# A change to a kernel

A Trainium2 kernel in raw Bass. Each change is traced through the code before it is run; then its result is given, and at the end why.

## The inputs

From the reference program:

~~~python
D_MODEL = 1024
BATCH = 1
SEQ = 128
DEPTH = 2
DEC_BATCH = 1
DEC_SEQ = 512
PAST_LEN = 256
GRID_W = 64
HEAD_DIM = 64
W_A = D_MODEL // 4
W_B = D_MODEL // 2
W_C = D_MODEL - W_A - W_B
H_A = W_A // HEAD_DIM
HD_A = HEAD_DIM
RWKV_DECAY_LORA = 64
RWKV_ICLR_LORA = 64
RWKV_GATE_LORA = 128
DECAY_SCALE = 0.606531
H_B = W_B // HEAD_DIM
DV = HEAD_DIM
DK = HEAD_DIM // 2
ROPE_PAIRS = DK // 4
ROPE_BASE = 10000.0
Q_BLOCK = 128
LRU_BW = HEAD_DIM
LRU_BLOCKS = W_C // LRU_BW
CONV_W = 4
CONV_LEFT = 2
LRU_C = 8.0
PEER_HEADS = 8
PEER_N_KEYS = 128
PEER_TOPK = 16
PEER_DQ = 256
N_EXPERTS = PEER_N_KEYS ** 2
PEER_BLOCK = 128
D_IN = 3 * W_A + 3 * W_B + 2 * W_C
SPLIT_POINTS = (W_A, 2 * W_A, 3 * W_A, 3 * W_A + W_B, 3 * W_A + 2 * W_B, 3 * W_A + 3 * W_B, 3 * W_A + 3 * W_B + W_C)
RMS_EPS = 1e-6
GN_EPS = 64e-5
kernel_name = 'hybrid_diffusion_rwkv7_diffattn_rglru_peer_step'
~~~

The reference program's inputs, by name, type and shape:

~~~text
x_prompt: float32 [1, 128, 1024]
x_sample: float32 [1, 512, 1024]
c: float32 [1, 1024]
cache_k: float32 [1, 2, 8, 256, 64]
cache_v: float32 [1, 2, 8, 256, 64]
state_rwkv: float32 [1, 2, 2, 4, 64, 64]
state_lru: float32 [1, 2, 2, 256]
c_ctx: float32 [1024]
mod_w: float32 [2, 1024, 6144]
mod_b: float32 [2, 6144]
norm1_g: float32 [2, 1024]
norm2_g: float32 [2, 1024]
w_in: float32 [2, 1024, 2816]
w_out: float32 [2, 1024, 1024]
rwkv_w0: float32 [2, 2, 256]
rwkv_wA: float32 [2, 2, 1024, 64]
rwkv_wB: float32 [2, 2, 64, 256]
rwkv_a0: float32 [2, 2, 256]
rwkv_aA: float32 [2, 2, 1024, 64]
rwkv_aB: float32 [2, 2, 64, 256]
rwkv_gA: float32 [2, 1024, 128]
rwkv_gB: float32 [2, 128, 256]
rwkv_kk: float32 [2, 256]
rwkv_ka: float32 [2, 256]
rwkv_rk: float32 [2, 4, 64]
rwkv_ln_g: float32 [2, 256]
diff_lq1: float32 [2, 32]
diff_lk1: float32 [2, 32]
diff_lq2: float32 [2, 32]
diff_lk2: float32 [2, 32]
diff_subln_g: float32 [2, 64]
lru_conv_w: float32 [2, 4, 256]
lru_conv_b: float32 [2, 256]
lru_wa: float32 [2, 2, 4, 64, 64]
lru_ba: float32 [2, 2, 256]
lru_wx: float32 [2, 2, 4, 64, 64]
lru_bx: float32 [2, 2, 256]
lru_lambda: float32 [2, 2, 256]
peer_wq: float32 [2, 1024, 2048]
peer_keys: float32 [2, 8, 2, 128, 128]
peer_u: float32 [2, 16384, 1024]
peer_v: float32 [2, 16384, 1024]
final_norm_g: float32 [1024]
~~~

## The kernel

This version passes the check below. Parts that the changes do not touch are left out, as marked.

~~~python
from contextlib import ExitStack
import numpy as np
import concourse.bass as bass
from concourse import mybir
F32 = mybir.dt.float32
U32 = mybir.dt.uint32
F32R = mybir.dt.float32r
BF16 = mybir.dt.bfloat16
ALU = mybir.AluOpType
ACT = mybir.ActivationFunctionType
AX = mybir.AxisListType
P = 128
D = 1024
DEPTH = 2
NS = 512
NPR = 128
NT = NS + NPR
TILES = NT // P
PAST = 256
GRID_W = 64
KC = D // P
HD = 64
# ... lines 23 to 26 left out
DK = 32
CC = 2
DECAY_SCALE = 0.606531
CH = 64
PH = 8
TOPK = 16
NKEY = 128
# ... lines 34 to 42 left out
CI = {}
# ... lines 44 to 48 left out
NKEEP = 4 * P
VI = {}
# ... lines 51 to 57 stand in the diff
class Counter:
    def __init__(self, eng, sem):
        self.eng, self.sem, self.n = eng, sem, 0
    def did(self, inst):
        inst.then_inc(self.sem, 1)
        self.n += 1
    def wait(self):
        self.eng.wait_ge(self.sem, self.n)
    def then(self, inst):
        self.did(inst)
        self.wait()
class Program:
    def __init__(self, nc, ctx, dram):
        self.nc, self.ctx, self.dram = nc, ctx, dram
        self.sems = []
        self.n = 0
    def sem(self, name):
        s = self.phase.enter_context(self.nc.semaphore(name))
# ... lines 76 to 88 stand in the diff
                        b += 1
                    pool.sem_clear(range(a, b))
        self.phase.close()
    def sb(self, st, name, shape, dt=F32):
        self.n += 1
        return st.enter_context(self.nc.sbuf_tensor(f"{name}_{self.n}", shape, dt))
def load_stage(g, l):
    nc, d = g.nc, g.dram
    loaded, done, ex = g.sem("vectors_loaded"), g.sem("lambda_steps"), g.sem("lambda_exps")
    sp, lam_exp = g.sem("softplus_steps"), g.sem("lru_lambda_exp")
    vec = g.vec
    def v(name, a=0, b=None):
        at, w = VI[name]
        return vec[:, at + a:at + (w if b is None else b)]
    g.v = v
    with nc.Block() as block:
        @block.sync
        def _(sync):
            sync.dma_start(vec[:, :], d["vecs"][l]).then_inc(loaded, 16)
        @block.vector
        def _(ve):
            c = Counter(ve, done)
            ve.wait_ge(loaded, 16)
            lq = v("lq").rearrange("p (a k) -> p a k", a=4)
# ... lines 113 to 117 left out
            c.then(ve.tensor_tensor(g.lam[:, 0:1], g.lam[:, 0:1], v("laminit"), ALU.add))
            c.then(ve.tensor_scalar(g.lam[:, 1:2], g.lam[:, 0:1], -1.0, None, ALU.mult))
            c.then(ve.tensor_scalar(g.lam[:, 2:3], v("laminit"), -1.0, 1.0, ALU.mult, ALU.add))
# ... lines 121 to 125 left out
        def _(act):
            c = Counter(act, sp)
            act.wait_ge(loaded, 16)
            act.wait_ge(done, 4)
            nc.scalar.activation(g.tiny[:, 2:4], g.tiny[:, 0:2], ACT.Exp).then_inc(ex, 1)
            nc.scalar.activation(g.nsp2[:, :], v("lam"), ACT.Exp, scale=-1.0).then_inc(lam_exp, 1)
            act.wait_ge(lam_exp, 1)
            c.did(nc.scalar.activation(g.nsp[:, :], g.nsp2[:, :], ACT.Ln, bias=1.0))
def split3(pe, out, lhs, rhs, start=True, stop=True):
    pe.matmul(out, lhs[1], rhs[0], start=start, stop=False)
    pe.matmul(out, lhs[0], rhs[1], start=False, stop=False)
    return pe.matmul(out, lhs[0], rhs[0], start=False, stop=stop)
def halves(ap):
    return ap.rearrange("p (h n) -> p h n", n=H2)
def gemm(g, name, weights, n_out, R, SR, rhs, take, source, prefetch=None):
# ... lines 141 to 144 left out
        before = source(st)
        raw = g.sb(st, f"{name}_raw", [P, R, KC, P])
        hi = g.sb(st, f"{name}_hi", [P, SR, KC, P], F32R)
        lo = g.sb(st, f"{name}_lo", [P, SR, KC, P], F32R)
        @block.sync
        def _(sync):
            sync.sem_inc(w_lo, R)
            if prefetch is not None:
                prefetch(sync)
            with sync.Fori(0, n_out // R) as i:
                for j in range(R):
                    sync.wait_ge(w_lo, i * R + (j + 1))
                    sync.dma_start(raw[:, j, :, :], weights(i * R + j)).then_inc(w_in[j], 16)
# ... lines 158 to 181 left out
            def column(i, j):
                pe.wait_ge(w_lo, i * R + (j + 1 + R))
                pe.wait_ge(taken, i * R + (j + 1))
                for h in range(2):
                    for kc in range(KC):
                        mm = chunk(j, h, kc)
                mm.then_inc(ready, 1)
# ... lines 189 to 204 left out
            def low(i, j):
                i, j = i + j // R, j % R
                ve.wait_ge(w_hi, i * R + (j + 1))
                s = j % SR
                ve.tensor_tensor(lo[:, s, :, :], raw[:, j, :, :], hi[:, s, :, :].bitcast(F32), ALU.subtract).then_inc(w_lo, 1)
            def turn(i, last):
                for j in range(R):
                    ve.wait_ge(ready, i * R + (j + 1 + SR))
                    take(ve, i * R + j, g.ps[:, 2 * j:2 * j + 2, 0:H2]).then_inc(taken, 1)
                    if not (last and j + SR >= R):
                        low(i, j + SR)
# ... lines 216 to 228 left out
    def __init__(self, g, st, weights, out, n):
        self.g, self.weights, self.out, self.n = g, weights, out, n
        self.ring = g.sb(st, "mod_ring", [P, 2, KC, MP])
        self.rows = g.sb(st, "mod_rows", [P, 2, MP])
        self.w_in = [g.sem(f"mod_w_loaded{i}") for i in range(2)]
        self.summed, self.row, self.turned, self.taken = (g.sem(f"mod_{x}") for x in ("summed", "row_taken", "transposed", "columns_taken"))
# ... lines 235 to 243 left out
        for kc in range(KC):
# ... lines 245 to 248 left out
    def turn(self, pe, i):
        pe.wait_ge(self.row, i + 1)
        if i >= 1:
            pe.wait_ge(self.taken, i)
        for c in range(MP // P):
            mm = pe.matmul(self.g.ps[:, 7, 2 * c:2 * c + 2], self.rows[:, i % 2, c * P:(c + 1) * P], self.g.groups[:, :],
                           start=True, stop=True)
        mm.then_inc(self.turned, 1)
# ... lines 257 to 277 left out
    loaded, silu, padded, grouped = (g.sem(f"cond_{x}") for x in ("loaded", "silu", "padded", "groups_ready"))
# ... lines 279 to 281 left out
        def _(sync):
            sync.dma_start(g.keep[:, :], d["consts"][:, 0:NKEEP]).then_inc(loaded, 16)
            sync.dma_start(g.cond[:, :, :], d["cond"]).then_inc(loaded, 16)
            mod.load(sync, range(DEPTH * NEARLY))
            sync.dma_start(g.xT[:, :, :], d["x"]).then_inc(loaded, 16)
            sync.wait_ge(loaded, 48)
        @block.vector
        def _(ve):
            ve.memset(g.scond[:, :, :], 0.0).then_inc(padded, 1)
            ve.wait_ge(loaded, 32)
            ve.tensor_reduce(g.groups[:, :], g.ident.rearrange("p (j m) -> p m j", m=MG)[:, 0:2, :], AX.X, ALU.add).then_inc(grouped, 1)
        @block.scalar
        def _(act):
            act.wait_ge(loaded, 32)
            act.wait_ge(padded, 1)
            nc.scalar.activation(g.scond[:, :, 0:2], g.cond[:, :, :], ACT.Silu).then_inc(silu, 1)
            for i in range(DEPTH * NEARLY + 1):
                mod.on_scalar(act, i)
        @block.tensor
        def _(pe):
            pe.wait_ge(silu, 1)
            pe.wait_ge(grouped, 1)
            for i in range(DEPTH * NEARLY + 1):
                mod.on_tensor(pe, i)
def mod_shifts(g, c, products, first, n, norm):
    v, ve = g.v, c.eng
# ... lines 308 to 313 left out
    steps = g.sem("mod_steps")
    with g.nc.Block() as block:
        @block.vector
        def _(ve):
            mod_shifts(g, Counter(ve, steps), g.modE[:, bass.ds(l * 2 * KC, 2 * KC), :], 0, 2 * KC, (0, "n1", 1))
def norm_programs(g, st, name, out, gain, shift, low=None):
    nc = g.nc
    sq_ready, sum_ready, r_ready, steps = (g.sem(f"{name}_{x}") for x in ("squared", "summed", "root", "steps"))
# ... lines 322 to 327 left out
        for kc in range(KC):
# ... lines 329 to 336 left out
        for kc in range(KC):
# ... lines 338 to 346 left out
        for kc in range(KC):
# ... lines 348 to 359 left out
        for kc in range(KC):
# ... lines 361 to 371 left out
    high, low = g.sem(f"{name}_high"), g.sem(f"{name}_low")
    def highs(act, chunks):
        for kc in chunks:
            nc.scalar.activation(hi[:, kc, :], src[:, kc, :], ACT.Copy).then_inc(high, 1)
    def lows(ve, chunks):
        for kc in chunks:
            ve.wait_ge(high, kc + 1)
            ve.tensor_tensor(lo[:, kc, :], src[:, kc, :], hi[:, kc, :].bitcast(F32), ALU.subtract).then_inc(low, 1)
    first, rest = range(KC // 2), range(KC // 2, KC)
# ... lines 381 to 393 left out
        hi = g.sb(st, "wvh", [P, 2, KC, VP], F32R)
        lo = g.sb(st, "wvl", [P, 2, KC, VP], F32R)
        @block.sync
        def _(sync):
            for c in range(NP):
                if c:
                    sync.wait_ge(w_lo, c)
                sync.dma_start(raw[:, :, :], d["w_v"][l, :, :, c * VP:(c + 1) * VP]).then_inc(w_in, 16)
        @block.scalar
        def _(act):
            for c in range(NP):
                act.wait_ge(w_in, 16 * (c + 1))
                if c >= 2:
                    act.wait_ge(ready, TILES * (c - 1))
                nc.scalar.activation(hi[:, c % 2, :, :], raw[:, :, :], ACT.Copy).then_inc(w_hi, 1)
# ... lines 409 to 422 left out
            def low(c):
                ve.wait_ge(w_hi, c + 1)
                ve.tensor_tensor(lo[:, c % 2, :, :], raw[:, :, :], hi[:, c % 2, :, :].bitcast(F32), ALU.subtract).then_inc(w_lo, 1)
# ... lines 426 to 436 left out
    loaded, out_done = g.sem("rope_consts_loaded"), g.sem("cache_stored")
# ... lines 438 to 443 left out
        at = CI["cos"][0]
# ... lines 445 to 456 left out
        def _(pe):
            pe.wait_ge(loaded, 64)
            for c in range(8):
                if c >= 2:
                    pe.wait_ge(sind, c - 1)
                pe.matmul(g.ps[:, c % 2, :], perm[:, :], g.proj[:, Q0 + c, 0:NS], start=True, stop=True).then_inc(rot, 1)
        @block.gpsimd
        def _(pool):
            pool.wait_ge(loaded, 64)
            for c in range(8):
                if c >= 2:
                    pool.wait_ge(added, c - 1)
                pool.tensor_tensor(tmp[:, 0, c % 2, :], g.proj[:, Q0 + c, 0:NS], cs[:, 0, :], ALU.mult).then_inc(cosd, 1)
# ... lines 470 to 480 left out
def head_sums(g, pe, src, ready, done, n_chunks=CA, first_bank=0):
# ... lines 482 to 488 left out
    sq, sums, steps, logs, roots = (g.sem(f"subln_{x}") for x in ("squared", "summed", "steps", "logs", "roots"))
# ... lines 490 to 502 left out
        def _(pe):
            head_sums(g, pe, lambda c: s[:, c, :], sq, sums, n_chunks=CB)
# ... lines 505 to 517 left out
    steps, agates, scans, out_st, gel = (g.sem(f"lru_{x}") for x in ("steps", "a_steps", "scans", "stored", "gelu"))
# ... lines 519 to 531 left out
        last = g.sb(st, "last", [P, 2, CC])
        @block.gpsimd
        def _(pool):
            pool.memset(w[:, :, :, :, :], 0.0).then_inc(zero, 1)
# ... lines 536 to 642 left out
    loaded, first, zs, z_tk = (g.sem(f"rwkv_{x}") for x in ("lora_loaded", "lora_in", "lora_summed", "lora_taken"))
# ... lines 644 to 655 left out
        def _(sync):
            sync.dma_start(wb[:, :, :], d["rwkv_B"][l]).then_inc(loaded, 16)
            sync.dma_start(gb[:, :], d["rwkv_gB"][l]).then_inc(loaded, 16)
            sync.dma_start(sc[:, :, :], d["consts"][:, CI["scanF"][0]:CI["scanF"][0] + 2 * NT]).then_inc(loaded, 16)
# ... lines 660 to 770 left out
def mix_stage(g, l, keep):
# ... lines 772 to 774 left out
    loaded, zeroed, stored, own, final = (g.sem(f"scan_{x}") for x in ("loaded", "zeroed", "stored", "steps", "final_states"))
    local, tok_ready, tok_taken = (g.sem(x) for x in ("local_outputs", "token_products", "token_products_taken"))
    s_ready, m_ready, e_done, r_ready, scaled = (
        g.sem(x) for x in ("scores_ready", "row_max_ready", "exps_ready", "weights_ready", "second_scaled"))
    comb, t_ready = g.sem("probs_combined"), g.sem("probs_transposed")
    pt_ready, o_ready, o_taken = g.sem("probsT_ready"), g.sem("attn_out_ready"), g.sem("attn_out_taken")
    A, B, C, W, S = 0, 1, 2, 3, 4
    OUT = CA * P
    with ExitStack() as st, nc.Block() as block:
        mask = g.sb(st, "mask", [P, 2, 2 * CH])
        low = g.sb(st, "low", [P, 3, CH])
# ... lines 786 to 800 left out
        sm = g.sb(st, "sm", [P, 2, 4])
# ... lines 802 to 1017 left out
        def _(ve):
            o = Counter(ve, own)
            def take(step, dr, name, products):
# ... lines 1021 to 1044 left out
                else:
# ... lines 1046 to 1052 left out
                    else:
# ... lines 1054 to 1056 left out
                        for c in range(CA):
                            last = ve.scalar_tensor_tensor(sz[:, dr, c, :], szt[:, c, :], pc[:, dr, c, ch:ch + 1],
# ... lines 1059 to 1061 left out
                        if i == 1:
                            out = g.outT[:, 0:CA, t * P:(t + 1) * P]
                            ve.wait_ge(local, products)
                            for bank in (A, B):
                                o.wait()
                                last = ve.tensor_tensor(out, out, g.ps[:, bank, OUT:OUT + CA * P].rearrange("p (c n) -> p c n", c=CA),
# ... lines 1068 to 1113 left out
def rwkv_finish(g, keep):
    nc, v = g.nc, g.v
    ar, gt, pc = keep
    sb_, ss, steps, sq, roots = (g.sem(f"rwkv_out_{x}") for x in ("bonus_in", "summed", "steps", "squared", "roots"))
    taken, logs = g.sem("rwkv_out_taken"), g.sem("rwkv_out_logs")
    with ExitStack() as st, nc.Block() as block:
# ... lines 1120 to 1146 left out
        def _(ve):
            k = Counter(ve, steps)
            flat = lambda n: g.flat[:, 1024 * (n % 4):1024 * (n % 4) + NT]
# ... lines 1150 to 1166 left out
def residual_take(g, part):
    def take(ve, oc, sums):
        for a, b in ((0, H2), (H2, NS), (NS, NT)):
            c, h = int(a >= NS), a // H2
            x = g.xT[:, bass.ds(oc, 1), a:b]
            i = ve.scalar_tensor_tensor(x, sums[:, h:h + 1, a - h * H2:b - h * H2], g.modT[:, bass.ds(part * KC + oc, 1), c], x,
                                        ALU.mult, ALU.add)
# ... lines 1174 to 1187 stand in the diff
    def load(self, sync, n, slot, first=False):
        if not first:
            sync.wait_ge(self.u_lo, n - 1)
        sync.dma_start(self.u[:, slot, :, :], self.g.dram["peer_u"][self.l, n]).then_inc(self.u_in[slot], 16)
    def u_high(self, act, n, slot, times, first=False):
        act.wait_ge(self.u_in[slot], times * 16)
        if not first:
            act.wait_ge(self.h_ready, n - 1)
        self.g.nc.scalar.activation(self.u2[0][:, slot, :, :], self.u[:, slot, :, :], ACT.Copy).then_inc(self.u_hi, 1)
    def u_low(self, ve, n, slot):
# ... lines 1198 to 1217 stand in the diff
        self.gelu(act, n, slot).then_inc(self.h_taken, 1)
# ... lines 1219 to 1225 stand in the diff
    lists = g.sem("sel_lists_done")
    NC = 2 * PH
    TAIL = P - TOPK // 2
    with ExitStack() as st, nc.Block() as block:
# ... lines 1230 to 1238 left out
        hi = g.sb(st, "hi", [P, 2, PH, TOPK], U32)
# ... lines 1240 to 1243 left out
        res = g.sb(st, "res", [P, 3, PH, TOPK])
        sm = g.sb(st, "sm", [P, 2, PH])
# ... lines 1246 to 1248 left out
        def _(sync):
            for n in range(IN_SELECT):
                hid.load(sync, n + 2, n % 2)
                hid.spill(sync, n, n % 2)
        @block.tensor
        def _(pe):
            def scores(t):
                if t >= 1:
                    pe.wait_ge(sc_taken, t)
# ... lines 1258 to 1264 stand in the diff
                pe.wait_ge(out_ready, t + 1)
                if t + 1 < TILES:
# ... lines 1267 to 1281 left out
        def _(act):
            def scores(t):
                act.wait_ge(sc_ready, t + 1)
                if t >= 1:
                    act.wait_ge(lists, t)
# ... lines 1287 to 1293 stand in the diff
            for t in range(TILES):
                for p, n in blocks(t):
# ... lines 1296 to 1306 left out
        def _(ve):
            k = Counter(ve, steps)
            def low(t, p):
                for q, n in blocks(t):
                    if q == p:
                        hid.u_low(ve, n + 2, n % 2)
# ... lines 1313 to 1335 left out
            for t in range(TILES):
# ... lines 1337 to 1382 left out
                for c in range(2):
                    k.did(ve.tensor_reduce(res[:, c, :, :], oh[:, c, :, :, :].rearrange("p m k h -> p h k m"), AX.X, ALU.add))
# ... lines 1385 to 1410 stand in the diff
        stage = g.sb(st, "stage", [P, 2, NKEY, GT_N])
        NO = GT_N // OCT
        def turns(eng, body):
            with eng.Fori(0, TG // 2 - 1) as i:
                for q in range(2):
                    body(i * 2 + q, q, i, False)
            for q in range(2):
                body(TG - 2 + q, q, TG // 2 - 1, True)
        @block.vector
# ... lines 1420 to 1431 stand in the diff
                keys = iota[:, :, :].unsqueeze(1).broadcast_to(dims)
# ... lines 1433 to 1435 left out
                for o in range(NO):
# ... lines 1437 to 1442 left out
                    for part in range(PARTS):
                        done = ve.tensor_tensor(oa[:, o % 2, part, :, :, :], ea[:, o % 2, :, :, :], col(2 + part, o), ALU.mult)
# ... lines 1445 to 1447 left out
        def _(pe):
            def tile(t, q, i, last):
                n, slot = t + (N0 + 1), 1 - q
                for o in range(NO):
# ... lines 1452 to 1454 left out
                    for m in range(OCT):
                        at = (4 + m // 4, (m % 4) * P)
# ... lines 1457 to 1461 left out
                    if not (last and q == 1):
# ... lines 1463 to 1469 stand in the diff
            turns(pe, tile)
        @block.scalar
        def _(act):
            act.sem_inc(taken, 1)
            act.sem_inc(store[0], 16)
# ... lines 1475 to 1485 left out
        def _(sync):
            def tile(t, q, i, last):
# ... lines 1488 to 1490 left out
                sync.wait_ge(taken, t * NO + (NO + 1))
                sync.dma_start(d["gates"][:, :, bass.ds(t, 1), :],
                               stage[:, q, :, :].rearrange("p (g b) n -> p g (b n)", b=GB).unsqueeze(2)).then_inc(store[q], 16)
# ... lines 1494 to 1523 stand in the diff
                sync.dma_start(v[:, b, :], d["peer_v"][l, :, bass.ds((i * GB + (2 * c + b)) * D, D)]).then_inc(v_in[b], 16)
            def load_gates(i):
                sync.dma_start(gw[:, :, :, :].rearrange("p t b n -> p (t b n)"),
                               d["gates"][:, bass.ds(i, 1), :, :].rearrange("p g t m -> p (g t m)")).then_inc(g_in, 16)
            def load_spilled(i, b):
                sync.dma_start(ha[:, b, :], d["hidden"][:, bass.ds(i * 2 + b, 1), :].rearrange("p o n -> p (o n)")).then_inc(s_in[b], 16)
            def turn(i, spilled, more):
# ... lines 1531 to 1553 left out
            with sync.Fori(0, LAST - 1) as i:
                turn(i, True, True)
            turn(LAST - 1, True, False)
# ... lines 1557 to 1562 stand in the diff
            def output(i, c):
                pe.wait_ge(v_lo, i * GB + (2 * c + 2))
                pe.wait_ge(w_lo, i * GB + (2 * c + 2 + 2))
                for n in range(YN):
                    t, half = divmod(n, 2)
                    m = c * YN + n
                    pe.wait_ge(y_taken, i * (2 * YN) + (m + 1))
                    for b in range(2):
                        j = 2 * c + b
# ... lines 1572 to 1582 stand in the diff
                act.wait_ge(v_in[b], i * 32 + 16 * (c + 1))
                nc.scalar.activation(v2[0][:, 2 * c + b, :], v[:, b, :], ACT.Copy).then_inc(v_hi, 1)
            def w_high(i, c, b):
                act.wait_ge(weighed, i * GB + (2 * c + b + 1))
                h = ha if c == 0 else hh
                nc.scalar.activation(w2[0][:, 2 * c + b, :], h[:, b, :], ACT.Copy).then_inc(w_hi, 1)
            def turn(i, last):
# ... lines 1590 to 1596 left out
                if not last:
                    for b in range(2):
                        hid.u_high(act, i * 2 + (AHEAD + 2 + b), b, i + (AHEAD // 2 + 2))
                    act.wait_ge(y_ready, i * (2 * YN) + 2 * YN)
                    for b in range(2):
                        v_high(i + 1, 0, b)
                    for b in range(2):
# ... lines 1604 to 1614 stand in the diff
                ve.wait_ge(v_hi, i * GB + (2 * c + b + 1))
# ... lines 1616 to 1624 left out
            def w_low(i, c, b):
                ve.wait_ge(w_hi, i * GB + (2 * c + b + 1))
                h = ha if c == 0 else hh
                ve.tensor_tensor(w2[1][:, 2 * c + b, :], h[:, b, :], w2[0][:, 2 * c + b, :].bitcast(F32), ALU.subtract).then_inc(w_lo, 1)
            def take(i, c, *groups):
                for n in groups:
                    t, half = divmod(n, 2)
                    m = c * YN + n
# ... lines 1633 to 1644 stand in the diff
                if not last:
                    hid.u_low(ve, i * 2 + (AHEAD + 2), 0)
# ... lines 1647 to 1660 stand in the diff
                if not last:
                    weigh(i + 1, 0, 1)
                take(i, 1, 6)
                if not last:
                    w_low(i + 1, 0, 0)
# ... lines 1666 to 1672 stand in the diff
            ve.sem_inc(w_lo, 2)
            for b in range(2):
                weigh(0, 0, b)
            for b in range(2):
# ... lines 1677 to 1695 stand in the diff
            for t in range(TILES):
                ve.wait_ge(tr, t + 1)
                c = int(t == TILES - 1)
                for kc in range(KC):
                    at = 1024 * (t % 4) + kc * P
# ... lines 1701 to 1703 left out
def build(nc, dram):
    ctx = ExitStack()
    with ctx:
        g = Program(nc, ctx, dram)
        g.ps = ctx.enter_context(nc.psum_tensor("ps", [P, 8, 512], F32))
        g.flat = g.ps[:, :, :].rearrange("p b n -> p (b n)")
        g.xT = g.sb(ctx, "xT", [P, KC, NT])
        g.keep = g.sb(ctx, "keep", [P, NKEEP])
        g.ident, g.ones, g.bones, g.iota = (g.keep[:, i * P:(i + 1) * P] for i in range(4))
# ... lines 1713 to 1729 left out
        with nc.Fori(0, DEPTH) as l:
# ... lines 1731 to 1737 left out
                    g.h2 = [g.sb(s2, f"h{x}", [P, KC, NT], F32R) for x in ("hi", "lo")]
# ... lines 1739 to 1753 left out
                    out2 = [g.sb(s2, f"out{x}", [P, KC, NT], F32R) for x in ("hi", "lo")]
                    gemm(g, "wout", lambda oc: dram["w_out"][l, oc], KC, 4, 2, out2, residual_take(g, 2),
                         lambda st: split_programs(g, "out", g.outT, *out2))
            g.end()
            g.begin()
# ... lines 1759 to 1764 stand in the diff
                        kt = g.sb(s3, "kt", [P, 2 * PH, P])
                        keys_loaded = g.sem("sel_keys_loaded")
                        qT = g.sb(s3, "qT", [P, 2 * PH, NT])
                        def prefetch(sync):
                            sync.dma_start(kt[:, :, :], dram["peer_keys"][l]).then_inc(keys_loaded, 16)
                            hid.load(sync, 0, 0, first=True)
                            hid.load(sync, 1, 1, first=True)
                        gemm(g, "query", lambda oc: dram["peer_wq"][l, oc], 2 * PH, 4, 2, g.h2,
# ... lines 1773 to 1783 stand in the diff
        with ExitStack() as s1:
            out = g.sb(s1, "out", [P, KC, NT])
            with ExitStack() as s2, nc.Block() as block:
                final = norm_programs(g, s2, "final", out, lambda kc, c: g.v("final", kc, kc + 1), None)
                @block.scalar
                def _(act):
                    final["scalar_first"](act)
                    final["scalar"](act)
# ... lines 1792 to 1795 left out
                def _(sync):
                    sync.dma_start(dram["y"], out[:, :, :]).then_inc(y_out, 16)
                    sync.wait_ge(y_out, 16)
def constants():
# ... lines 1800 to 1806 left out
    tok = np.arange(NS)
# ... lines 1808 to 1821 left out
    return np.concatenate([np.asarray(parts[k], np.float32) for k in CI], axis=1)
def kernel(**inputs):
# ... lines 1824 to 1826 left out
    L = DEPTH
    def chunks(x):
# ... lines 1829 to 1837 left out
    cols = {
# ... lines 1839 to 1843 left out
        "ba": vec(w["lru_ba"].reshape(L, -1)), "bx": vec(w["lru_bx"].reshape(L, -1)), "lam": vec(w["lru_lambda"].reshape(L, -1)),
        "lq": np.broadcast_to(np.concatenate([w[f"diff_{n}"] for n in ("lq1", "lk1", "lq2", "lk2")], 1)[:, None, :], (L, P, 4 * DK)),
# ... lines 1846 to 1851 stand in the diff
    blocks = [GB * q + b for half in ((0, 1), (2, 3)) for q in range(NG) for b in half]
    mod_w = w["mod_w"].reshape(L, KC, P, NM, MP)
    arrays = {
# ... lines 1855 to 1868 left out
        "lru_w": lru.transpose(0, 1, 4, 5, 2, 3, 6),
        "peer_wq": chunks(w["peer_wq"]),
# ... lines 1871 to 1876 stand in the diff
    dram = {k: nc.dram_tensor(k, a.shape, F32, kind="ExternalInput").ap() for k, a in arrays.items()}
    outs = {
        "y": (P, KC, NT), "new_k": (L, P, CB, NPR), "new_v": (L, P, 512),
        "new_rwkv": (L, 2, HD, 2, CA, HD), "new_lru": (L, P, 2, CC),
# ... lines 1881 to 1888 stand in the diff
    return (
# ... lines 1890 to 1895 left out
~~~

## The check

Each version is built for the chip and then run in the instruction-level simulator with its race detector on. The run must end, and the outputs must be finite and agree with the reference within bounds. A version can fail by a data race, a semaphore race, a deadlock, NaN or inf, wrong values, a read of memory that it has not written, or a refusal by the build. The simulator fills memory that was never written with NaN and refuses most reads of bytes that still belong to an earlier tile.

## Change 1, to the kernel above

~~~diff
--- before.py
+++ after.py
@@ -51,7 +51,7 @@
 _at = 0
 for _n, _w in (("mod_b", 48), ("n1", 8), ("n2", 8), ("w0", 4), ("a0", 4), ("kk", 2), ("ka", 2), ("rk", 2),
                ("lng", 2), ("sub", 1), ("convw", 8), ("convb", 2), ("ba", 4), ("bx", 4), ("lam", 4),
-               ("lq", 4 * DK), ("laminit", 1), ("final", 8), ("h0", 4)):
+               ("lq", 4 * DK), ("laminit", 1), ("final", 8), ("h0", 4), ("rows", 1)):
     VI[_n] = (_at, _w)
     _at += _w
 NVEC = _at
@@ -76,13 +76,15 @@
         self.sems.append(s)
         return s
     def begin(self):
-        self.phase, self.sems = ExitStack(), []
+        self.phase, self.sems, self.gathers = ExitStack(), [], []
     def end(self):
         nums = sorted(s.num for s in self.sems)
         runs = [n for n in nums if n - 1 not in nums]
         with self.nc.Block() as block:
             @block.gpsimd
             def _(pool):
+                for x in self.gathers:
+                    pool.dma_reset(range(x.num, x.num + 1))
                 for a in runs:
                     b = a
                     while b in nums:
@@ -1174,14 +1176,16 @@
         return i
     return take
 AHEAD = 64
-PER_TILE = 9
-IN_SELECT = 44
+PER_TILE = 10
+IN_SELECT = 48
+ND = NS
+ORDER = [TILES - 1, *range(TILES - 1)]
 class HiddenAhead:
     def __init__(self, g, st, l):
         self.g, self.l = g, l
         self.u = g.sb(st, "u", [P, 2, KC, P])
         self.u2 = [g.sb(st, f"u{x}", [P, 2, KC, P], F32R) for x in ("hi", "lo")]
-        self.hh = g.sb(st, "hh", [P, 2, NT])
+        self.hh = g.sb(st, "hh", [P, 2, ND])
         self.u_in = [g.sem(f"u_loaded{i}") for i in range(2)]
         self.spilled = [g.sem(f"hidden_stored{i}") for i in range(2)]
         self.u_hi, self.u_lo, self.h_ready, self.h_taken = (g.sem(f"exp_{x}") for x in ("u_high", "u_low", "h_ready", "h_taken"))
@@ -1198,20 +1202,19 @@
         ve.wait_ge(self.u_hi, n + 1)
         ve.tensor_tensor(self.u2[1][:, slot, :, :], self.u[:, slot, :, :], self.u2[0][:, slot, :, :].bitcast(F32),
                          ALU.subtract).then_inc(self.u_lo, 1)
-    def products(self, pe, slot, h):
-        for kc in range(KC):
-            mm = split3(pe, self.g.ps[:, 2 * slot + h, 0:H2], [x[:, slot, kc, :] for x in self.u2],
-                        [x[:, kc, h * H2:(h + 1) * H2] for x in self.g.h2], start=(kc == 0), stop=(kc == KC - 1))
+    def products(self, pe, slot, chunks):
+        for kc in chunks:
+            mm = split3(pe, self.g.ps[:, slot, :], [x[:, slot, kc, :] for x in self.u2],
+                        [x[:, kc, 0:ND] for x in self.g.h2], start=(kc == 0), stop=(kc == KC - 1))
         return mm
     def hidden(self, pe, n, slot, first=False):
         pe.wait_ge(self.u_lo, n + 1)
         if not first:
             pe.wait_ge(self.h_taken, n - 1)
-        self.products(pe, slot, 0)
-        self.products(pe, slot, 1).then_inc(self.h_ready, 1)
+        self.products(pe, slot, range(KC)).then_inc(self.h_ready, 1)
     def gelu(self, act, n, slot):
         act.wait_ge(self.h_ready, n + 1)
-        return self.g.nc.scalar.activation(halves(self.hh[:, slot, :]), self.g.ps[:, 2 * slot:2 * slot + 2, 0:H2], ACT.Gelu)
+        return self.g.nc.scalar.activation(self.hh[:, slot, :], self.g.ps[:, slot, :], ACT.Gelu)
     def gelu_to_spill(self, act, n, slot, times, first=False):
         if not first:
             act.wait_ge(self.spilled[slot], times * 16)
@@ -1219,7 +1222,16 @@
     def spill(self, sync, n, slot):
         sync.wait_ge(self.h_taken, n + 1)
         sync.dma_start(self.g.dram["hidden"][:, bass.ds(n, 1), :], self.hh[:, slot, :].unsqueeze(1)).then_inc(self.spilled[slot], 16)
-def select_stage(g, l, qT, sel, kt, loaded, hid):
+class Gathered:
+    def __init__(self, g, st):
+        self.rows_u = g.sb(st, "rows_u", [P, P], U32)
+        self.rows_v = g.sb(st, "rows_v", [P, P], U32)
+        self.share = g.sb(st, "share", [P, P])
+        self.act = g.sb(st, "act", [P, P])
+    def row_numbers(self, ve, k, rows, first, second, base):
+        k.then(ve.scalar_tensor_tensor(self.act[:, :], first, float(NKEY), second, ALU.mult, ALU.add))
+        k.did(ve.tensor_scalar(rows[:, :], self.act[:, :], base, None, ALU.add))
+def select_stage(g, l, qT, sel, kt, loaded, hid, own):
     nc, d = g.nc, g.dram
     sc_ready, sc_taken, steps = (g.sem(f"sel_{x}") for x in ("scores_ready", "scores_taken", "steps"))
     dif, ex, out_ready, tr, tr_tk = (g.sem(f"sel_{x}") for x in ("differences", "exps", "selected", "transposed", "transposes_taken"))
@@ -1258,7 +1270,7 @@
                 if t >= 2:
                     pe.wait_ge(tr_tk, t - 1)
                 for i in range(NC):
-                    mm = pe.matmul(g.ps[:, 4 + i // 4, (i % 4) * P:(i % 4 + 1) * P], qT[:, i, t * P:(t + 1) * P], kt[:, i, :],
+                    mm = pe.matmul(g.ps[:, 4 + i // 4, (i % 4) * P:(i % 4 + 1) * P], qT[:, i, ORDER[t] * P:(ORDER[t] + 1) * P], kt[:, i, :],
                                    start=True, stop=True)
                 mm.then_inc(sc_ready, 1)
             def turned(t):
@@ -1287,7 +1299,7 @@
                 nc.scalar.activation(s[:, :, :], g.flat[:, NC * P:2 * NC * P], ACT.Copy).then_inc(sc_taken, 1)
             def selected(t):
                 act.wait_ge(tr, t + 1)
-                nc.scalar.activation(sel[:, :, t * P:(t + 1) * P], g.ps[:, 4, 0:3 * P], ACT.Copy).then_inc(tr_tk, 1)
+                nc.scalar.activation(sel[:, :, ORDER[t] * P:(ORDER[t] + 1) * P], g.ps[:, 4, 0:3 * P], ACT.Copy).then_inc(tr_tk, 1)
             hid.u_high(act, 0, 0, 1, first=True)
             hid.u_high(act, 1, 1, 1, first=True)
             scores(0)
@@ -1385,26 +1397,31 @@
                     if c == 0:
                         low(t, 7)
                 k.then(ve.reciprocal(sm[:, 1, :], sm[:, 0, :]))
-                ve.tensor_tensor(res[:, 2, :, :], res[:, 2, :, :], sm[:, 1, :].unsqueeze(2).broadcast_to([P, PH, TOPK]),
-                                 ALU.mult).then_inc(out_ready, 1)
+                each = sm[:, 1, :].unsqueeze(2).broadcast_to([P, PH, TOPK])
+                if ORDER[t] == TILES - 1:
+                    flat = [res[:, c, :, :].rearrange("p h k -> p (h k)") for c in range(2)]
+                    own.row_numbers(ve, k, own.rows_u, *flat, g.v("rows"))
+                    k.then(ve.tensor_tensor(own.share[:, :].rearrange("p (h k) -> p h k", h=PH), res[:, 2, :, :], each, ALU.mult))
+                ve.tensor_tensor(res[:, 2, :, :], res[:, 2, :, :], each, ALU.mult).then_inc(out_ready, 1)
                 low(t, 8)
+                low(t, 9)
 GT_N = 32
-TG = NT // GT_N
+TG = ND // GT_N
 GB = 4
 NG = NKEY // GB
 H2 = NT // 2
 OCT = 16
 DUO = 2
 PARTS = 3
-def gates_stage(g, l, sel, hid, store):
+def gates_stage(g, l, sel, hid, store, own):
     nc, d = g.nc, g.dram
     b_ready, a_ready, mm_ready, taken = (g.sem(f"gate_{x}") for x in ("b_onehots", "a_onehots", "products", "taken"))
     a_eq, steps = g.sem("gate_a_equal"), g.sem("gate_steps")
     N0 = IN_SELECT
     with ExitStack() as st, nc.Block() as block:
         iota = g.sb(st, "iota_tokens", [P, NKEY, DUO], BF16)
-        s16 = g.sb(st, "sel16", [P, 2 + PARTS, NT], BF16)
-        rest = g.sb(st, "rest", [P, 2, NT])
+        s16 = g.sb(st, "sel16", [P, 2 + PARTS, ND], BF16)
+        rest = g.sb(st, "rest", [P, 2, ND])
         ea = g.sb(st, "ea", [P, 2, OCT // DUO, NKEY, DUO], BF16)
         oa = g.sb(st, "oa", [P, 2, PARTS, OCT // DUO, NKEY, DUO], BF16)
         ob = g.sb(st, "ob", [P, 2, OCT // DUO, NKEY, DUO], BF16)
@@ -1420,12 +1437,13 @@
         def _(ve):
             k = Counter(ve, steps)
             k.did(ve.tensor_copy(iota[:, :, :], g.iota.unsqueeze(2).broadcast_to([P, NKEY, DUO])))
-            k.did(ve.tensor_copy(s16[:, 0:3, :], sel[:, :, :]))
+            k.did(ve.tensor_copy(s16[:, 0:3, :], sel[:, :, 0:ND]))
             k.wait()
             for i in range(1, PARTS):
-                last = sel[:, 2, :] if i == 1 else rest[:, 0, :]
+                last = sel[:, 2, 0:ND] if i == 1 else rest[:, 0, :]
                 k.then(ve.tensor_tensor(rest[:, i - 1, :], last, s16[:, 1 + i, :], ALU.subtract))
                 k.then(ve.tensor_copy(s16[:, 2 + i, :], rest[:, i - 1, :]))
+            own.row_numbers(ve, k, own.rows_v, sel[:, 0, ND:NT], sel[:, 1, ND:NT], g.v("rows"))
             ve.sem_inc(mm_ready, 2)
             def tile(t, q, i, last):
                 dims = [P, OCT // DUO, NKEY, DUO]
@@ -1463,7 +1481,7 @@
                         if o == 0:
                             pe.wait_ge(hid.u_lo, n + 1)
                             pe.wait_ge(hid.h_taken, n - 1)
-                        half = hid.products(pe, slot, o)
+                        half = hid.products(pe, slot, range(o * KC // NO, (o + 1) * KC // NO))
                         if o == NO - 1:
                             half.then_inc(hid.h_ready, 1)
             hid.hidden(pe, N0, 0)
@@ -1494,30 +1512,65 @@
             hid.load(sync, N0 + 2, 0)
             hid.load(sync, N0 + 3, 1)
             turns(sync, tile)
-def experts_stage(g, l, acc, hid, gates_stored):
+RING = 6
+HEAD = 8
+PER_TURN = 6
+FIRST_V = (P - HEAD) // PER_TURN + 1
+STEPS = 32
+GROUPS = P // STEPS
+STEPS_PER_TURN = 3
+WIN = 2 * STEPS - 1
+def experts_stage(g, l, acc, hid, gates_stored, own):
     nc, d = g.nc, g.dram
-    YN = 2 * TILES
+    YN = 2 * (ND // P)
     v_in = [g.sem(f"v_loaded{i}") for i in range(2)]
     s_in = [g.sem(f"spill_loaded{i}") for i in range(2)]
     g_in = g.sem("gates_loaded")
     v_hi, v_lo, weighed, w_hi, w_lo, y_ready, y_taken = (
         g.sem(f"exp_{x}") for x in ("v_high", "v_low", "weighed", "w_high", "w_low", "y_ready", "y_taken"))
+    row_in = [g.sem(f"row_gathered{i}") for i in range(RING)]
+    g.gathers += row_in
+    turned_h, tok_ready, dots, acted, shared, turned_w, w_ready, zeros, cols, steps = (
+        g.sem(f"own_{x}") for x in ("h_turned", "h_ready", "dots", "acts_ready", "acts_weighed", "acts_turned", "acts_moved",
+                                    "windows_zeroed", "columns_set", "values_added"))
     hh = hid.hh
     with ExitStack() as st, nc.Block() as block:
         v = g.sb(st, "v", [P, 2, D])
         gw = g.sb(st, "gw", [P, TG, GB, GT_N])
-        ha = g.sb(st, "ha", [P, 2, NT])
+        ha = g.sb(st, "ha", [P, 2, ND])
         v2 = [g.sb(st, f"v{x}", [P, GB, D], F32R) for x in ("hi", "lo")]
-        w2 = [g.sb(st, f"w{x}", [P, GB, NT], F32R) for x in ("hi", "lo")]
+        w2 = [g.sb(st, f"w{x}", [P, GB, ND], F32R) for x in ("hi", "lo")]
+        tok = g.sb(st, "htok", [P, D])
+        ring = g.sb(st, "ring", [P, RING, D])
+        wt = own.act
+        windows = tok[:, 0:STEPS_PER_TURN * GROUPS * WIN]
+        win = windows.rearrange("p (r j n) -> p r j n", r=STEPS_PER_TURN, j=GROUPS)
         LAST = NG - 1
         def stores_done(eng):
             for q in range(2):
                 eng.wait_ge(gates_stored[q], 16 * (TG // 2 + 1))
                 eng.wait_ge(hid.spilled[q], 16 * (AHEAD // 2))
-        def turns(eng, turn):
-            with eng.Fori(0, LAST) as i:
-                turn(i, False)
-            turn(LAST, True)
+        def token(n):
+            return n % GROUPS * STEPS + n // GROUPS
+        def steps_of(i):
+            return range((i - FIRST_V) * STEPS_PER_TURN, min((i - FIRST_V + 1) * STEPS_PER_TURN, STEPS))
+        @block.gpsimd
+        def _(pool):
+            stores_done(pool)
+            u_rows = d["peer_u_rows"]
+            v_rows = d["peer_v"].rearrange("l i (j d) -> (l i j) d", d=D)
+            for m in range(2 * P):
+                if m < P:
+                    if m >= RING:
+                        pool.wait_ge(dots, m - RING + 1)
+                    table, rows = u_rows, own.rows_u[:, m:m + 1]
+                else:
+                    if m - RING < P:
+                        pool.wait_ge(dots, m - RING + 1)
+                    else:
+                        pool.wait_ge(steps, (m - RING - P) // GROUPS + 1)
+                    table, rows = v_rows, own.rows_v[:, token(m - P):token(m - P) + 1]
+                pool.indirect_dma_start(ring[:, m % RING, :], None, table, bass.IndirectOffsetOnAxis(rows, 0)).then_inc(row_in[m % RING], 16)
         @block.sync
         def _(sync):
             def load_v(i, c, b):
@@ -1557,6 +1610,12 @@
             turn(LAST, False, False)
         @block.tensor
         def _(pe):
+            def tokens_first():
+                for kc in range(KC):
+                    for j, x in enumerate(g.h2):
+                        mm = pe.matmul(g.flat[:, 1024 + kc * P:1024 + (kc + 1) * P], x[:, kc, ND:NT].bitcast(F32), g.ident,
+                                       start=(j == 0), stop=(j == 1))
+                mm.then_inc(turned_h, 1)
             def hidden(i):
                 for b in range(2):
                     hid.hidden(pe, i * 2 + (AHEAD + b), b)
@@ -1572,11 +1631,34 @@
                         mm = split3(pe, g.ps[:, 4 + m % 4, :], [x[:, j, t * P:(t + 1) * P] for x in w2],
                                     [x[:, j, half * 512:(half + 1) * 512] for x in v2], start=(b == 0), stop=(b == 1))
                     mm.then_inc(y_ready, 1)
-            def turn(i, last):
+            def values(s):
+                pe.wait_ge(cols, s + 1)
+                for j in range(GROUPS):
+                    m = P + s * GROUPS + j
+                    pe.wait_ge(row_in[m % RING], 16 * (m // RING + 1))
+                for half in range(2):
+                    for j in range(GROUPS):
+                        m = P + s * GROUPS + j
+                        mm = pe.matmul(g.ps[j * STEPS:(j + 1) * STEPS, 2 + half, :],
+                                       win[:, s % STEPS_PER_TURN, j, STEPS - 1 - s:WIN - s],
+                                       ring[:, m % RING, half * 512:(half + 1) * 512],
+                                       start=(s == 0), stop=(s == STEPS - 1), skip_group_check=True)
+                mm.then_inc(steps, 1)
+            def turn(i):
                 hidden(i)
                 output(i, 0)
                 output(i, 1)
-            turns(pe, turn)
+            tokens_first()
+            with pe.Fori(0, FIRST_V) as i:
+                turn(i)
+            pe.wait_ge(shared, 1)
+            pe.transpose(g.ps[:, 2, 0:P], own.act[:, :], g.ident).then_inc(turned_w, 1)
+            for i in range(FIRST_V, NG):
+                mine = list(steps_of(i))
+                for k, stage in enumerate((lambda: hidden(i), lambda: output(i, 0), lambda: output(i, 1))):
+                    stage()
+                    for s in mine[k:k + 1]:
+                        values(s)
         @block.scalar
         def _(act):
             def v_high(i, c, b):
@@ -1604,11 +1686,22 @@
                         w_high(i + 1, 0, b)
             act.sem_inc(y_ready, YN)
             stores_done(act)
+            act.wait_ge(turned_h, 1)
+            nc.scalar.activation(tok[:, :], g.flat[:, 1024:2048], ACT.Copy).then_inc(tok_ready, 1)
             for b in range(2):
                 v_high(0, 0, b)
             for b in range(2):
                 w_high(0, 0, b)
-            turns(act, turn)
+            with act.Fori(0, FIRST_V - 1) as i:
+                turn(i, False)
+            act.wait_ge(dots, P)
+            nc.scalar.activation(own.act[:, :], own.act[:, :], ACT.Gelu).then_inc(acted, 1)
+            turn(FIRST_V - 1, False)
+            act.wait_ge(turned_w, 1)
+            nc.scalar.activation(wt[:, :], g.ps[:, 2, 0:P], ACT.Copy).then_inc(w_ready, 1)
+            with act.Fori(FIRST_V, LAST) as i:
+                turn(i, False)
+            turn(LAST, True)
         @block.vector
         def _(ve):
             def v_low(i, c, b):
@@ -1633,12 +1726,33 @@
                     ve.wait_ge(y_ready, i * (2 * YN) + (m + 1 + YN))
                     a = acc[:, t, half * 512:(half + 1) * 512]
                     ve.tensor_tensor(a, a, g.ps[:, 4 + m % 4, :], ALU.add).then_inc(y_taken, 1)
-            def turn(i, last):
+            def dot(column, slot, times):
+                ve.wait_ge(row_in[slot], times * 16)
+                x = ring[:, slot, :]
+                ve.scalar_tensor_tensor(x, x, 1.0, tok[:, :], ALU.mult, ALU.mult,
+                                        accum_out=own.act[:, column]).then_inc(dots, 1)
+            def column(s):
+                if s >= STEPS_PER_TURN:
+                    ve.wait_ge(steps, s - STEPS_PER_TURN + 1)
+                ve.tensor_copy(win[:, s % STEPS_PER_TURN, :, STEPS - 1],
+                               wt[:, :].rearrange("p (j s) -> p j s", s=STEPS)[:, :, s]).then_inc(cols, 1)
+            def turn(i, last, dotted, mine):
+                def dotting(*which):
+                    for q in which if dotted else ():
+                        m = HEAD + q
+                        dot(bass.ds(i * PER_TURN + m, 1), m % RING, i + (m // RING + 1))
                 v_low(i, 1, 0)
                 v_low(i, 1, 1)
+                for s in mine[:2]:
+                    column(s)
+                dotting(0, 1)
                 weigh(i, 1, 0)
+                dotting(2)
                 w_low(i, 1, 0)
+                dotting(3)
                 weigh(i, 1, 1)
+                for s in mine[2:]:
+                    column(s)
                 take(i, 0, 0)
                 w_low(i, 1, 1)
                 take(i, 0, 1, 2)
@@ -1647,14 +1761,17 @@
                 take(i, 0, 3, 4)
                 if not last:
                     hid.u_low(ve, i * 2 + (AHEAD + 3), 1)
-                take(i, 0, 5, 6, 7, 8, 9)
+                take(i, 0, 5, 6)
+                dotting(4)
+                take(i, 0, 7)
                 take(i, 1, 0, 1)
                 if not last:
                     v_low(i + 1, 0, 0)
-                take(i, 1, 2, 3)
+                take(i, 1, 2)
                 if not last:
                     v_low(i + 1, 0, 1)
-                take(i, 1, 4)
+                take(i, 1, 3, 4)
+                dotting(5)
                 if not last:
                     weigh(i + 1, 0, 0)
                 take(i, 1, 5)
@@ -1666,7 +1783,6 @@
                 take(i, 1, 7)
                 if not last:
                     w_low(i + 1, 0, 1)
-                take(i, 1, 8, 9)
             stores_done(ve)
             ve.memset(acc[:, :, :], 0.0).then_inc(y_taken, 4)
             ve.wait_ge(y_taken, 4)
@@ -1677,19 +1793,39 @@
                 v_low(0, 0, b)
             for b in range(2):
                 w_low(0, 0, b)
-            turns(ve, turn)
+            ve.wait_ge(tok_ready, 1)
+            for m in range(HEAD):
+                dot(slice(m, m + 1), m % RING, m // RING + 1)
+            with ve.Fori(0, FIRST_V - 1) as i:
+                turn(i, False, True, ())
+            ve.wait_ge(acted, 1)
+            ve.tensor_tensor(own.act[:, :], own.act[:, :], own.share[:, :], ALU.mult).then_inc(shared, 1)
+            ve.wait_ge(dots, P)
+            ve.memset(windows, 0.0).then_inc(zeros, 1)
+            turn(FIRST_V - 1, False, False, ())
+            ve.wait_ge(zeros, 1)
+            ve.wait_ge(w_ready, 1)
+            for i in range(FIRST_V, NG):
+                turn(i, i == LAST, False, list(steps_of(i)))
 def fold_stage(g, acc):
     nc = g.nc
-    tr, tk = g.sem("fold_transposed"), g.sem("fold_taken")
-    with nc.Block() as block:
+    tr, tk, moved = g.sem("fold_transposed"), g.sem("fold_taken"), g.sem("fold_gathered_moved")
+    with ExitStack() as st, nc.Block() as block:
+        last = g.sb(st, "last", [P, D])
+        @block.scalar
+        def _(act):
+            nc.scalar.activation(last[:, :], g.flat[:, 2 * 512:2 * 512 + D], ACT.Copy).then_inc(moved, 1)
         @block.tensor
         def _(pe):
             for t in range(TILES):
                 if t >= 4:
                     pe.wait_ge(tk, t - 3)
+                if t == 1:
+                    pe.wait_ge(moved, 1)
                 for kc in range(KC):
                     at = 1024 * (t % 4) + kc * P
-                    mm = pe.transpose(g.flat[:, at:at + P], acc[:, t, kc * P:(kc + 1) * P], g.ident)
+                    src = acc[:, t, kc * P:(kc + 1) * P] if t < TILES - 1 else last[:, kc * P:(kc + 1) * P]
+                    mm = pe.transpose(g.flat[:, at:at + P], src, g.ident)
                 mm.then_inc(tr, 1)
         @block.vector
         def _(ve):
@@ -1759,6 +1895,7 @@
             with ExitStack() as s1:
                 g.h2 = [g.sb(s1, f"h{x}", [P, KC, NT], F32R) for x in ("hi", "lo")]
                 hid = HiddenAhead(g, s1, l)
+                own = Gathered(g, s1)
                 with ExitStack() as s2:
                     sel = g.sb(s2, "sel", [P, 3, NT])
                     with ExitStack() as s3:
@@ -1773,11 +1910,11 @@
                              lambda ve, oc, sums: ve.tensor_copy(qT[:, bass.ds(oc, 1), :].rearrange("p o (h n) -> p (o h) n", n=H2), sums),
                              lambda st: norm_programs(g, st, "norm2", g.h2[0], lambda kc, c: g.gain[:, 1, kc, c:c + 1],
                                                       lambda kc, c: g.modT[:, 3 * KC + kc, c:c + 1], low=g.h2[1]), prefetch)
-                        select_stage(g, l, qT, sel, kt, keys_loaded, hid)
+                        select_stage(g, l, qT, sel, kt, keys_loaded, hid, own)
                     gates_stored = [g.sem(f"gate_stored{i}") for i in range(2)]
-                    gates_stage(g, l, sel, hid, gates_stored)
-                acc = g.sb(s1, "acc", [P, TILES, D])
-                experts_stage(g, l, acc, hid, gates_stored)
+                    gates_stage(g, l, sel, hid, gates_stored, own)
+                acc = g.sb(s1, "acc", [P, ND // P, D])
+                experts_stage(g, l, acc, hid, gates_stored, own)
                 fold_stage(g, acc)
             g.end()
         g.begin()
@@ -1846,6 +1983,7 @@
         "laminit": np.broadcast_to(lam_init[:, None, None], (L, P, 1)),
         "final": np.broadcast_to(w["final_norm_g"].reshape(1, KC, P).transpose(0, 2, 1), (L, P, KC)),
         "h0": vec(w["state_lru"][0].reshape(L, -1)),
+        "rows": np.broadcast_to(np.arange(L, dtype=np.float32)[:, None, None] * NKEY * NKEY, (L, P, 1)),
     }
     x = np.concatenate([w["x_sample"][0], w["x_prompt"][0]], 0)
     lru = np.stack([w["lru_wa"], w["lru_wx"]], 1).reshape(L, 2, 2, CC, 2, HD, HD)
@@ -1871,6 +2009,7 @@
         "peer_keys": w["peer_keys"].reshape(L, 2 * PH, NKEY, P).transpose(0, 3, 1, 2),
         "peer_u": w["peer_u"].reshape(L, NKEY, NKEY, KC, P).transpose(0, 2, 4, 3, 1)[:, blocks],
         "peer_v": w["peer_v"].reshape(L, NKEY, NKEY * D),
+        "peer_u_rows": w["peer_u"].reshape(L * NKEY * NKEY, D),
     }
     arrays = {k: np.ascontiguousarray(a) for k, a in arrays.items()}
     nc = bacc.Bacc("TRN2", target_bir_lowering=False, num_devices=1)
@@ -1881,8 +2020,8 @@
     }
     for k, s in outs.items():
         dram[k] = nc.dram_tensor(k, s, F32, kind="ExternalOutput").ap()
-    dram["gates"] = nc.dram_tensor("gates", (P, NG, NT // GT_N, GB * GT_N), F32, kind="Internal").ap()
-    dram["hidden"] = nc.dram_tensor("hidden", (P, AHEAD, NT), F32, kind="Internal").ap()
+    dram["gates"] = nc.dram_tensor("gates", (P, NG, TG, GB * GT_N), F32, kind="Internal").ap()
+    dram["hidden"] = nc.dram_tensor("hidden", (P, AHEAD, ND), F32, kind="Internal").ap()
     build(nc, dram)
     r = run_bass_kernel_spmd(nc, [arrays], core_ids=[0]).results[0]
     y = r["y"].transpose(2, 1, 0).reshape(NT, D)
~~~

### Trace

1. Hunks in order.
- `VI` gains `("rows", 1)`; `begin`/`end` gain `gathers` and `dma_reset`.
- `PER_TILE` 10, `IN_SELECT` 48, `ND` 512; `hh` shrinks; `products` uses one bank per slot (0, 1).
- New `Gathered` (`rows_u`, `rows_v`, `share`, `act`); select visits tiles in `ORDER` 4,0,1,2,3 and adds `low(t, 9)`.
- Gates: `TG` 16, `ND` columns, `rows_v`, products split by `kc`.
- Experts: `YN` 8, a 6-slot `ring`, `tok`, windows, Pool gathers, 16 new semaphores, banks 2 and 3 for tile 4.
- Fold: `last` copied from banks 2 and 3. Host: `rows`, `peer_u_rows`, smaller DRAM tensors.

2. Hidden-block counts. Select does n = 0..47, gates n = 48 and then `t + (N0 + 1)` for `t` 0..15. Sync loads `n + 2` up to 49 in select, then `N0 + 2` = 50 in slot 0 and 51 in slot 1; 48 is even, so parity holds. 48 + 16 = 64 = `AHEAD`. Five tiles of 10 give 50 places for 48 blocks; the body of `blocks` is left out, as it was for 45 places and 44 blocks. Counts close.

3. Product banks. N = 512 fp32 is exactly one 2 KiB bank. In gates `range(o * KC // NO, (o + 1) * KC // NO)` with `NO` = 2 gives kc 0..3, then 4..7; `start` only at kc 0. The gate matmuls between them use banks 4..7, and the Trainium skill says `first_mm` clears only its own bank, so the open group survives. Before writing for n, PE waits `h_taken` n - 1, so the gelu of n - 2 in that bank is finished. Closed.

4. Row numbers. `k.then(ve.reciprocal(...))` waits for every counted reduction, so `res[:, 0:2]` is complete. At `t` = 0 `ORDER` is 4, so `rows_u` is [token, slot]. `act` is written with `k.then` before `rows` reads it; `share` is computed before `res[:, 2]` is scaled in place. In gates, `rows_v` from `sel[:, :, 512:640]` is [slot, token]. Values reach 32767, exact in fp32. `rows` is l * 16384, and `peer_u_rows` and `(l i j) d` number rows as l*16384 + first*128 + second. Whether `res[:, 0]` is the first key rests on left-out lines, though the name and the transposed `peer_u` order agree. No fault.

5. Dots and ring. `FIRST_V` = 120 // 6 + 1 = 21. Eight head dots plus 20 turns of 6 make 128. In turn i, place q handles m = 8 + 6i + q; slot is `(8 + q) % 6` and the awaited count is i + (8+q)//6 + 1. For i = 0, q = 0: slot 2, second filling, 32. For i = 19, q = 5: m = 127, slot 1, 19 + 2 + 1 = 22 = 127//6 + 1. Pool waits `dots` m - 5 before refilling, so the dot of m - 6 is done. One gather per semaphore is in flight, which is what the skill's DMA page asks. Does each index agree with its writer? Yes. Closed.

6. Value gathers. m = 128..133 wait `dots` 123..128. m = 134 waits `steps` 1; its slot held m = 128, read by step 0. m = 138 waits 2; its slot held 132, step 1. m = 255 waits (121)//4 + 1 = 31; its slot held 249, step (121)//4 = 30, done at count 31. PE step 1 needs 132..135, and 134, 135 only need step 0. No cycle here.

7. Windows. `win` uses 3*4*63 = 756 of the 1024 floats in `tok`. Only column 31 is nonzero; slice 31 - s..63 - s puts it at place s. `token(s*4 + j)` = 32j + s, and `column` copies `wt[:, 32j + s]`. Output row 32j + s therefore holds the right token. Memset follows `dots` 128, so `tok` is no longer read; `zeros` is awaited before `column`. Reuse: `column(3)` waits `steps` 1, the finish of step 0. Closed.

8. Accumulation in banks 2 and 3. Four groups per bank have outputs at partitions 0, 32, 64, 96. Do their `start` flags erase each other? The skill's PSUM page makes the zero region bank × 32-partition quadrant, and groups in different quadrants independent. Step 0 starts each quadrant once; steps 1..31 add. Stationary [128, 32], moving [128, 512], both fp32, are legal shapes, and the tensor-engine page lists 96 among column positions. Whether the builder derives that position is not printed.

9. Bank 2 history. `tokens_first` fills banks 2 and 3; ACT reads them after `turned_h`, then `tok_ready` reaches the Vector dots, `acted`, `shared`, and PE transposes. ACT copies after `turned_w`; `w_ready` precedes `column(0)`, and PE waits `cols` 1 before step 0. Every bank handover is ordered. `tokens_first` sums hi and lo in fp32 with the identity; each 128-column group finishes before the next `start`.

10. `own.act` handover. ACT gelu waits `dots` 128; Vector multiplies after `acted`; PE reads after `shared`; ACT overwrites after `turned_w`. Ordered.

11. Deadlock at turn 20. ACT finishes turn 19, including `w_high(20, 0, b)`, before waiting `dots` 128. Vector's last dot precedes `weigh(20, 0, 0)`, so ACT's `w_high(20, 0, 0)` comes after that dot, and the dot waits for nothing that ACT does after turn 19. Vector waits `acted`, sent next by ACT. PE's turn 20 proceeds meanwhile, then waits `shared`, already sent. ACT waits `turned_w` after its turn 20. No loop.

12. Deadlock at turn 21. PE does `hidden(21)`, then `values(0)` needing `cols` 1, before `output(21, 0)`. Vector first does `v_low(21, 1, 0)` and `(21, 1, 1)`. Could ACT's `v_high(21, 1, b)` wait for `output(21, 0)`? Its caller is left out. A wait for that output's completion would already be a cycle in the passing order, because groups 4..7 need `take(i, 0, 0..3)`, which follow both `v_low` calls. `values(1)` needs `column(1)`, issued with column 0. `values(2)` needs `column(2)`, before `take(i, 0, 0)`. In turn 22 columns 3, 4, 5 need steps 1, 2, 3, all on PE turn 21. Turn 31 has steps 30, 31 only. Closed as far as printed.

13. Takes. `YN` = 8: c = 0 takes 0; 1,2; 3,4; 5,6; 7. c = 1 takes 0,1; 2; 3,4; 5; 6; 7. PE waits i*16 + m + 1; with 4 pre-counted, group m - 4 in the same bank has been taken. Closed.

14. Fold. ACT copies banks 2 and 3 while PE writes banks 0 and 1 for tile 0; tile 1 waits `moved`. Tile 4 reads `last`, after `moved`. Closed.

15. Space in experts, bytes: `xT` 20480, `keep` 2048, `h2` 40960, hidden buffers 28672, own 2048, `acc` 16384, `v` 8192, `gw` 8192, `ha` 4096, `v2` 32768, `w2` 16384, `tok` 4096, `ring` 24576. Sum 208896. The limit by the skill's SBUF page is about 208 KiB, leaving about 3,900. `vec` is 245 floats, 980 bytes; `modT` about 384, `modE` and `gain` a few hundred. The remaining persistent tensors are in left-out lines; those whose use is printed are small, so the total probably fits, narrowly.

16. Phase end. All 256 gathers are awaited by Vector or PE before the end block; `dma_reset` then precedes `sem_clear` on Pool. `stores_done(pool)` keeps gathers off memory the gate stores still read.

17. Weighing. No ordering or index fault appears. The remaining risks are a refusal, from space or from the fp32 column tile at partition 96, and a stall in left-out select interleaving. The riskiest new access is the refill of `ring` under PE, closed by `pool.wait_ge(steps, (m - RING - P) // GROUPS + 1)`. The forecast is a pass.

Verdict before the run: it passes the check (chance of passing: 70 in 100).

### Result

The version passed the check. It also gave the right result on a Trainium2 chip.

## Why change 1 passed

A near version failed with a data race:

~~~text
RaceCondition: Single-core race (core 0)
WRITE(htok_135) without proper synchronization with prior op READ(stage_126) that updates gate_stored1 to 144, but this WRITE only waited on gate_stored1 >= 128. The prior op is SDMA packets on HWDGE queue of SP (qSPDynamicHW) engines 0,1,2,3,4,5,6,7,8,9,10,11,12,13,14,15 (#234 on engine 0).
Prior Instruction I-12510 :  SP DMACopy wait:S[gate_taken]>=33 out=[dt.float32@gates_set+1920:[[2048, 4096], [1, 1], [1, 128]]] in=[dt.float32@stage_126_set+4096:[[8192, 128], [128, 32], [1, 128]]] queue=qSPDynamicHW mode=Copy oob_is_err=True cce_op=AluOpType.bypass single_packet=False ant_dge_precooked=False  update:S[gate_stored1]+=16
[cut]
~~~

From that version to this one:

~~~diff
--- before.py
+++ after.py
@@ -1686,7 +1686,7 @@
                         w_high(i + 1, 0, b)
             act.sem_inc(y_ready, YN)
+            stores_done(act)
             act.wait_ge(turned_h, 1)
             nc.scalar.activation(tok[:, :], g.flat[:, 1024:2048], ACT.Copy).then_inc(tok_ready, 1)
-            stores_done(act)
             for b in range(2):
                 v_high(0, 0, b)
~~~

The place that could most easily have broken is the first write of `tok`. The gates stage ends without waiting for its last stores, so SP's DMAs may still be reading `stage` when the experts stage begins. By the near version's message, `htok` takes bytes that the last store still reads.

The rule is in the code and the message. The count must reach `16 * (TG // 2 + 1)` = 16 * 9 = 144 on each `gates_stored[q]` before a reused byte is written. The skill's DMA page agrees that only the full increment means all data has landed.

In the near version ACT ran `nc.scalar.activation(tok[:, :], g.flat[:, 1024:2048], ACT.Copy)` ahead of `stores_done(act)`. It had only the earlier wait, `gate_stored1 >= 128`, while the store named there raises the count to 144, so WRITE(htok_135) raced READ(stage_126). `turned_h` comes from PE and says nothing about the stores.

Here `stores_done(act)` precedes both `turned_h` and the copy. The kernel before the change had no `tok`; its `stores_done(act)` preceded ACT's `v_high` writes. The gathers into `ring` have their own `stores_done(pool)`, and Vector calls `stores_done(ve)` before its memset of `acc`.

The trace in hindsight. The forecast was right. No step tested `tok`'s first write against the stores: step 9 follows it only through `turned_h` and `tok_ready`, and step 16 closes the same hazard for the Pool gathers alone. Step 17 names the `ring` refill as riskiest instead.

Step 2 is false in "`t + (N0 + 1)` for `t` 0..15": `if not (last and q == 1)` drops `t` = 15, so `t` runs 0..14 and n ends at 63; the total of 64 stands.

Steps 4, 12 and 15 rested partly on left-out lines, and step 8 left the column position open. The pass settles the space, the build's acceptance of the partition-96 output and the absence of a stall; the chip run gave the right result as well.

To carry over. When a change adds a buffer in a stage that reuses memory still read by the previous stage's DMA stores, find each engine's first write into it and check that before that write this engine has waited for the stores' full count, or for a later signal of an engine that had waited for it, not merely somewhere in its program.
